# A change to a kernel

A Trainium2 kernel in raw Bass. Each change is traced through the code before it is run; then its result is given, and at the end why.

## The inputs

From the reference program:

~~~python
D_MODEL = 1024
BATCH = 1
SEQ = 128
DEPTH = 2
DEC_BATCH = 1
DEC_SEQ = 512
PAST_LEN = 128
GRID_W = 64
Q_BLOCK = 128
EPS = 1e-6
ROPE_THETA = 10000.0
H_A = 4
DH_A = 32
H_B = 4
DH_B = 64
WIN_R = 8
WIN_C = 16
H_C = 4
Q_LORA = 256
KV_LORA = 128
NOPE_C = 32
ROPE_C = 32
DV_C = 64
CONV_CH = 256
CONV_K = 31
N_BRANCH = 4
N_GROUPS = 4
EXPERTS_PER_GROUP = 4
N_EXPERTS = 16
TOP_K = 2
D_EXPERT = 256
A_QK = H_A * 2 * DH_A
A_V = H_A * 2 * DH_A
B_W = H_B * DH_B
IN_SIZES = (A_QK, A_QK, A_V, B_W, B_W, B_W, Q_LORA, KV_LORA, ROPE_C, 2 * CONV_CH)
IN_COLS = 2 * A_QK + A_V + 3 * B_W + Q_LORA + KV_LORA + ROPE_C + 2 * CONV_CH
kernel_name = 'hybrid_diffusion_prefix_step'
~~~

The reference program's inputs, by name, type and shape:

~~~text
x_prompt: float32 [1, 128, 1024]
x_sample: float32 [1, 512, 1024]
cache_a_k: float32 [1, 2, 128, 4, 64]
cache_a_v: float32 [1, 2, 128, 4, 64]
cache_b_k: float32 [1, 2, 128, 4, 64]
cache_b_v: float32 [1, 2, 128, 4, 64]
cache_c_kv: float32 [1, 2, 128, 128]
cache_c_krope: float32 [1, 2, 128, 32]
c: float32 [1, 1024]
c_ctx: float32 [1024]
norm1_g: float32 [2, 1024]
norm2_g: float32 [2, 1024]
w_ada: float32 [2, 1024, 6144]
b_ada: float32 [2, 6144]
w_in: float32 [2, 1024, 2464]
a_lambda: float32 [2, 4, 32]
a_subln_g: float32 [2, 64]
a_wo: float32 [2, 256, 1024]
b_rpb: float32 [2, 4, 15, 31]
b_wo: float32 [2, 256, 1024]
c_q_norm_g: float32 [2, 256]
c_kv_norm_g: float32 [2, 128]
c_wuq: float32 [2, 256, 256]
c_wukv: float32 [2, 128, 384]
c_wo: float32 [2, 256, 1024]
d_conv_w: float32 [2, 31, 256]
d_conv_b: float32 [2, 256]
d_ln_g: float32 [2, 256]
d_ln_b: float32 [2, 256]
d_wo: float32 [2, 256, 1024]
w_gate: float32 [2, 1024, 4096]
b_gate: float32 [2, 4096]
w_out: float32 [2, 1024, 1024]
moe_w_group: float32 [2, 1024, 4]
moe_b_group: float32 [2, 4]
moe_w_expert: float32 [2, 1024, 16]
moe_b_expert: float32 [2, 16]
moe_w1: float32 [2, 16, 1024, 512]
moe_w2: float32 [2, 16, 256, 1024]
final_norm_g: float32 [1024]
~~~

## The kernel

This version passes the check below. Parts that the changes do not touch are left out, as marked.

~~~python
import math
from contextlib import ExitStack
import concourse.bass as bass
import numpy as np
from concourse import mybir
F32 = mybir.dt.float32
F16 = mybir.dt.float16
BF16 = mybir.dt.bfloat16
I32 = mybir.dt.int32
ALU = mybir.AluOpType
ACT = mybir.ActivationFunctionType
AX_X = mybir.AxisListType.X
ds = bass.ds
P = 128
# ... lines 15 to 17 left out
CTX, LAT = 128, 512
TOK = CTX + LAT
TILES = TOK // P
EPS = 1e-6
GRID_W = 64
# ... lines 23 to 25 left out
HEADS = 4
# ... lines 27 to 45 left out
MAPS = 16
HDS = 12
class Signal:
    def __init__(self, sem, per_layer, before=0):
        self.sem, self.per_layer, self.before = sem, per_layer, before
    def __call__(self, layer, n):
        return self.sem, layer * self.per_layer + (self.before + n)
def build(nc, t):
    ctx = ExitStack()
    with ctx:
        def sb(name, shape, dt=F32):
            return ctx.enter_context(nc.sbuf_tensor(name, shape, dt))
        def sig(name, per_layer=0, before=0):
            return Signal(ctx.enter_context(nc.semaphore(name)), per_layer, before)
        xT = sb("xT", [P, KC, TOK])
        hpart = sb("hpart", [P, KC * TOK])
        hhi = hpart[:, 0:KC * TOK // 2].bitcast(F16).rearrange("p (k n) -> p k n", k=KC)
        hlo = hpart[:, KC * TOK // 2:KC * TOK].bitcast(F16).rearrange("p (k n) -> p k n", k=KC)
# ... lines 64 to 66 left out
        arena = sb("arena", [P, 23072])
        scratch = sb("scratch", [P, 4100])
        bias = sb("bias", [P, HEADS, 14, GRID_W])
        rsb = sb("rsb", [P, TOK])
        zhi = rsb[:, :].bitcast(F16).rearrange("p (c n) -> p c n", c=2)
        zlo = sb("zlo", [P, 2, TOK], F16)
        ident = sb("ident", [P, P])
# ... lines 74 to 81 left out
        rowg = sb("rowg", [P, 64 + 256 + 128])
# ... lines 83 to 92 left out
        stat = sb("stat", [P, 3, MAPS])
        cfa = sb("cfa", [P, 2, 4])
        cstat = sb("cstat", [P, 3, 10])
        ostat = sb("ostat", [P, 3, 4])
# ... lines 97 to 107 left out
        PS = ctx.enter_context(nc.psum_tensor("PS", [P, 4, 1024], F32))
        proj = arena[:, 0:TILES * TOKCOLS].rearrange("p (t n) -> p t n", t=TILES)
        AR = TILES * TOKCOLS * 2
        ab = arena[:, :].bitcast(F16)
        kThi = ab[:, AR:AR + 4608].rearrange("p (c k) -> p c k", c=6)
        kTlo = ab[:, AR + 4608:AR + 9216].rearrange("p (c k) -> p c k", c=6)
        vhi = ab[:, AR + 9216:AR + 13824].rearrange("p (c k) -> p c k", c=6)
        vlo = ab[:, AR + 13824:AR + 18432].rearrange("p (c k) -> p c k", c=6)
        qThi = ab[:, AR + 18432:AR + 22272].rearrange("p (c k) -> p c k", c=6)
        qTlo = ab[:, AR + 22272:AR + 26112].rearrange("p (c k) -> p c k", c=6)
        oThi = ab[:, 0:3840].rearrange("p (c k) -> p c k", c=6)
# ... lines 119 to 125 stand in the diff
        mlo = ab[:, AR + 21504:AR + 26624].rearrange("p (c k) -> p c k", c=KC)
        mwf = [wf[0][:, :], wf[1][:, :]] + [arena[:, 2048 * n:2048 * (n + 1)] for n in range(4)]
        mpt = [arena[:, 8192 + 1024 * n:8192 + 1024 * (n + 1)].bitcast(F16) for n in range(8)]
        mwhi = [whi[0][:, :], whi[1][:, :]] + mpt[0:4]
        mwlo = [wlo[0][:, :], wlo[1][:, :]] + mpt[4:8]
        htok = arena[:, 16384:16384 + TILES * D].rearrange("p (t n) -> p t n", t=TILES)
# ... lines 132 to 137 left out
        xtok = arena[:, 0:TILES * D].rearrange("p (t n) -> p t n", t=TILES)
        ytok = arena[:, 0:TILES * D].rearrange("p (t n) -> p t n", t=TILES)
# ... lines 140 to 156 left out
        ex = scratch[:, 0:2560].rearrange("p (s n) -> p s n", s=4)
        wmix = scratch[:, 2560:3840].rearrange("p (s n) -> p s n", s=2)
        osq = scratch[:, 3840:4096]
# ... lines 160 to 188 left out
        iota, before = rk[:, 0:P], rk[:, P:2 * P]
# ... lines 190 to 199 left out
        def pr(pair):
            return PS[:, pair, 384:1024]
        SEG = [(0, CTX), (CTX, TOK)]
        def bank(n, w=512):
            return PS[:, n // 2, 512 * (n % 2):512 * (n % 2) + w]
# ... lines 205 to 274 left out
        own_out = sig("own_out", 6 * 16)
        s_done = sig("s_done", TILES * MAPS)
        mx_ready = sig("mx_ready", TILES * MAPS)
        ex_ready = sig("ex_ready", TILES * MAPS)
        mix_ready = sig("mix_ready", TILES * 4)
        pt_done = sig("pt_done", TILES * HDS)
        pt_hi = sig("pt_hi", TILES * HDS)
        pt_ready = sig("pt_ready", TILES * HDS, 1)
        pv_done = sig("pv_done", TILES * HDS)
        rec_ready = sig("rec_ready", TILES * HDS)
        o_ready = sig("o_ready", TILES * HDS)
        ovar_ready = sig("ovar_ready", TILES)
        ostd_ready = sig("ostd_ready", TILES)
        on_ready = sig("on_ready", TILES)
        ot_done = sig("ot_done", TILES)
        ot_hi = sig("ot_hi", TILES)
        ot_ready = sig("ot_ready", TILES, 1)
# ... lines 292 to 333 left out
        def passes(pe, out, st_hi, st_lo, mv_hi, mv_lo, first, last):
            for n, (st, mv) in enumerate(((st_hi, mv_hi), (st_hi, mv_lo), (st_lo, mv_hi))):
                ins = pe.matmul(out, st, mv, start=first and n == 0, stop=last and n == 2)
            return ins
        def passes640(pe, pair, st_hi, st_lo, mv_hi, mv_lo, first, last):
            for n, (st, mv) in enumerate(((st_hi, mv_hi), (st_hi, mv_lo), (st_lo, mv_hi))):
                for a, b in SEG:
                    ins = pe.matmul(pr(pair)[:, a:b], st, mv[:, a:b], start=first and n == 0, stop=last and n == 2)
            return ins
        def loops(eng):
# ... lines 344 to 349 stand in the diff
        def _(sp):
            for dst, src in ((ident, t["k_ident"]),
                             (bandf, t["k_band"]), (crow[0:KC, :], t["c_ctx"].rearrange("(k p) -> k p", p=P)),
                             (crow[KC:2 * KC, :], t["c"].rearrange("b (k p) -> (b k) p", p=P)),
                             (crow[2 * KC:3 * KC, :], t["final_norm_g"].rearrange("(k p) -> k p", p=P)),
# ... lines 355 to 357 left out
            with sp.Fori(0, LAYERS) as l:
# ... lines 359 to 363 left out
                small = [
# ... lines 365 to 373 left out
                    (rowg[:, 0:64], t["a_subln_g"][ds(l, 1), :].partition_broadcast(P)),
                    (rowg[:, 64:320], t["c_q_norm_g"][ds(l, 1), :].partition_broadcast(P)),
                    (rowg[:, 320:448], t["c_kv_norm_g"][ds(l, 1), :].partition_broadcast(P)),
# ... lines 377 to 409 left out
                for c, (name, w) in enumerate((("cache_a_k", 256), ("cache_b_k", 256), ("cache_a_v", 256),
# ... lines 411 to 416 left out
                for name, a, n in (("new_a_k", 256, 256), ("new_a_v", C_AV, 256), ("new_b_k", 1024, 256),
# ... lines 418 to 420 left out
                    sp.dma_start(dst, proj[:, 0, a:a + n]).then_inc(own_out.sem, 16)
                sp.dma_start(t["new_c_kv"][:, ds(l, 1)].rearrange("b o s d -> (b o s) d"), proj[:, 0, C_CKV:C_CKR]
                             ).then_inc(own_out.sem, 16)
# ... lines 424 to 469 left out
            sp.wait_ge(*own_out(LAYERS - 1, 6 * 16))
# ... lines 471 to 476 left out
        def _(pe):
# ... lines 478 to 485 left out
            pe.transpose(PS[:, 1, 0:3 * KC], crow[:, :], ident[0:3 * KC, 0:3 * KC]).then_inc(cond_t.sem, 1)
# ... lines 487 to 494 left out
            with pe.Fori(0, LAYERS) as l:
# ... lines 496 to 501 left out
                pe.transpose(bank(6)[0:31, 168:228], rprow[:, :], ident[0:60, 0:60]).then_inc(par_t.sem, 1)
# ... lines 503 to 549 left out
                for (a, b), z0 in zip(SEG, (0, CTX + PAD)):
                    for c in range(2):
                        ins = pe.matmul(pr(0)[:, a:b], ones[:, :], zacc[:, c, z0:z0 + b - a], start=c == 0, stop=c == 1)
                ins.then_inc(mu_done.sem, 1)
                for c in range(2):
                    pe.wait_ge(*zsq_ready(l, c + 1))
                    for a, b in SEG:
                        ins = pe.matmul(pr(1)[:, a:b], ones[:, :], zsg[:, c, a:b], start=c == 0, stop=c == 1)
# ... lines 558 to 561 left out
                for n in range(TILES + 1):
# ... lines 563 to 568 left out
                    for c in range(4):
                        ins = pe.transpose(bank(4 + 2 * (n % 2))[:, c * P:(c + 1) * P], src[:, c * P:(c + 1) * P], ident[:, :])
                    ins.then_inc(ab_t.sem, 1)
                    if own:
                        if n >= 2:
                            pe.wait_ge(*ab_ready(l, 2 * n - 2))
                        for c in range(4):
                            ins = pe.transpose(bank(5 + 2 * (n % 2))[:, c * P:(c + 1) * P],
                                               proj[:, n, C_BQ + c * P:C_BQ + (c + 1) * P], ident[:, :])
# ... lines 578 to 581 left out
                    for c in range(0 if own else 2, 3):
                        src = cn[:, c * P:(c + 1) * P] if own else cache[:, 1024:1152]
                        ins = pe.transpose(bank(0)[:, c * P:(c + 1) * P], src, ident[:, :])
# ... lines 585 to 597 left out
                    for c in range(0 if own else 2, 4):
                        ins = pe.transpose(bank(3)[:, c * P:(c + 1) * P], qkc[:, c * P:(c + 1) * P], ident[:, :])
# ... lines 600 to 603 left out
                def score(ti, tile, m):
                    if ti or m >= 2:
                        pe.wait_ge(*ex_ready(l, ti * MAPS + m - 1))
                    if m < 8:
                        lo, n, c = 32 * (m % 4), 32, m // 4
                    else:
                        lo, n, c = 64 * (m % 2), 64, (m - 8) // 2 + 2
                    q = (slice(lo, lo + n), c, slice(tile * P, (tile + 1) * P))
                    for a, b in SEG if tile else SEG[:1]:
# ... lines 613 to 620 stand in the diff
                        src = wmix[:, hd % 2, :]
                    else:
# ... lines 623 to 629 stand in the diff
                    ins.then_inc(pt_done.sem, 1)
                def values(ti, tile, hd):
                    pe.wait_ge(*pt_ready(l, ti * HDS + hd + 1))
                    if ti or hd >= 2:
                        pe.wait_ge(*o_ready(l, ti * HDS + hd - 1))
                    kts = range(TILES) if tile else (5,)
                    for c, kt in enumerate(kts):
                        ins = passes(pe, bank(6 + hd % 2, 64), pthi[:, hd % 2, c * P:(c + 1) * P],
# ... lines 638 to 657 stand in the diff
                    for b in range(4):
                        pe.wait_ge(*w_lo(l, d2 * 4 + (V_GATE + b + 1)))
                        bhi = [oThi[:, 2 * b + k, :] if b < 3 else zhi[:, k, :] for k in range(2)]
                        blo = [oTlo[:, 2 * b + k, :] if b < 3 else zlo[:, k, :] for k in range(2)]
                        for c in range(2):
                            pe.wait_ge(*m_used(l, d2 * 8 + (2 * b + c - 1)))
# ... lines 664 to 686 left out
                for k in range(KC):
                    pe.wait_ge(*hf_ready(l, KC + k + 1))
                    for a, b in SEG:
                        ins = pe.matmul(pr(3)[0:20, a:b], wr[:, k, :], hf[:, k % 2, a:b], start=k == 0, stop=k == KC - 1)
                    if k >= 2:
                        pe.wait_ge(*htk_ready(l, k - 1))
                    for tile in range(TILES):
                        ins = pe.transpose(pr(k % 2)[:, tile * P:(tile + 1) * P], hf[:, k % 2, tile * P:(tile + 1) * P],
                                           ident[:, :])
                    ins.then_inc(hf_used.sem, 1)
                pe.wait_ge(*lg_ready(l, 1))
                for tile in range(TILES):
                    ins = pe.matmul(bank(4)[:, tile * 20:(tile + 1) * 20], lgT[:, tile * P:(tile + 1) * P],
                                    ident[0:20, 0:20], start=True, stop=True)
# ... lines 701 to 713 left out
                def turn_rows(c, j, ci, first=False):
# ... lines 715 to 717 left out
                    for k in range(KC):
                        ins = pe.transpose(PS[:, 0, k * P:(k + 1) * P], xg[j][:, k * P:(k + 1) * P], ident[:, :])
# ... lines 720 to 780 left out
        def _(act):
# ... lines 782 to 789 left out
            act.copy(schi[:, :, :], scf[:, :, :]).then_inc(cond_f.sem, 1)
            act.wait_ge(*x_odd(0, 2))
            def squares(l, n):
# ... lines 793 to 797 left out
                act.activation(rsb[:, :], rsb[:, :], ACT.Sqrt).then_inc(std_ready.sem, 1)
            def modulate(l, n):
                for k in range(KC):
# ... lines 801 to 803 left out
                    for s, (a, b) in enumerate(SEG):
                        ins = act.activation(hf[:, k % 2, a:b], tmp[:, k % 2, a:b], ACT.Identity,
                                             bias=ada[:, 24 * n + k, s:s + 1])
                    ins.then_inc(hf_ready.sem, 1)
            with act.Fori(0, LAYERS) as l:
                def high(v, j, dst=None, n=2048):
                    act.wait_ge(w_in[j].sem, l * (V_ALL // 2 * 16) + (v // 2 + 1) * 16)
                    act.copy(whi[j][:, 0:n] if dst is None else dst, wf[j][:, 0:n]).then_inc(w_hi.sem, 1)
                def high_at(i, v, j, step=2):
                    act.wait_ge(w_in[j].sem, l * (V_ALL // 2 * 16) + i * (8 * step) + (v // 2 + 1) * 16)
                    act.copy(whi[j][:, :], wf[j][:, :]).then_inc(w_hi.sem, 1)
                act.wait_ge(*params_in(l, 21 * 16))
                act.copy(wuhi[:, :], wuf[:, :]).then_inc(wu_hi.sem, 1)
                act.wait_ge(*lam_sum(l, 1))
                act.activation(lamt[:, 66:68], lamt[:, 64:66], ACT.Exp).then_inc(lam_exp.sem, 1)
# ... lines 819 to 829 left out
                for c in range(2):
                    act.wait_ge(*du_done(l, 3 + c))
                    act.activation(zsg[:, c, :], pr(2 + c), ACT.Sigmoid).then_inc(sig_ready.sem, 1)
                high(V_IN + 3, 1)
                for u in range(2, IN_UNITS):
                    n = 256 if u < IN_UNITS - 1 else 160
                    for tile in range(TILES):
                        g = (u - 2) * TILES + tile
                        act.wait_ge(*proj_done(l, g + 1))
                        act.copy(proj[:, tile, 256 * (u - 2):256 * (u - 2) + n], bank(g % 8, n)
# ... lines 840 to 846 left out
                act.activation(rsb[:, :], rsb[:, :], ACT.Sqrt).then_inc(zstd_ready.sem, 1)
                for c in range(2):
                    act.wait_ge(*zn_ready(l, c + 1))
                    act.activation(zs[:, c, :], zc[:, c, :], ACT.Silu, bias=pcol[:, PC_LB + c:PC_LB + c + 1],
# ... lines 851 to 853 left out
                for br, col in enumerate((C_AV, C_BV)):
                    act.copy(vhi[:, 1:5, 256 * br:256 * br + 256], proj[:, 1:5, col:col + 256])
                    act.copy(vhi[:, 5, 256 * br:256 * br + 256], proj[:, 0, col:col + 256])
                act.copy(vhi[:, 0, 0:512], cache[:, 512:1024]).then_inc(v_hi.sem, 1)
                act.wait_ge(*cv_var(l, 1))
                act.activation(cstat[:, 1, :], cstat[:, 0, :], ACT.Sqrt).then_inc(cv_std.sem, 1)
# ... lines 860 to 863 left out
                def turned(n, br, src, ready):
                    tk = slice(n * P, (n + 1) * P)
                    act.mul(qThi[:, 2 * br:2 * br + 2, tk], src[:, 0:256].rearrange("p (c n) -> p c n", c=2), SCALE[br])
                    act.copy(kThi[:, 2 * br:2 * br + 2, cols(n)], src[:, 256:512].rearrange("p (c n) -> p c n", c=2)
                             ).then_inc(ready.sem, 1)
                for n in range(TILES + 1):
# ... lines 870 to 874 left out
                    else:
                        act.wait_ge(*ab_t(l, 11))
                        act.copy(kThi[:, 0:4, cols(n)], bank(6).rearrange("p (c n) -> p c n", c=4)
# ... lines 878 to 882 left out
                    act.copy(cThi[:, lo:384], bank(0)[:, lo:384]).then_inc(cT_hi.sem, 1)
# ... lines 884 to 888 left out
                    if own:
                        act.copy(qkc[:, 0:256], bank(1, 256))
                    krope = proj[:, n, C_CKR:C_CKR + 32] if own else cache[:, 1152:1184]
                    qk = qkc[:, 256:512].rearrange("p (h n) -> p h n", h=4)
                    act.copy(qk[:, :, 0:32], kv[:, :, 0:32])
                    act.copy(qk[:, :, 32:64], krope.rearrange("p (o n) -> p o n", o=1).to_broadcast([P, 4, 32]))
                    act.copy(vhi[:, kt, 512:768].rearrange("p (h n) -> p h n", h=4), kv[:, :, 32:96]
                             ).then_inc(qkc_raw.sem, 1)
                    act.wait_ge(*c_t(l, n + 1))
                    if own:
                        turned(n, 2, bank(3), c_hi)
# ... lines 900 to 943 stand in the diff
                    high(V_GATE + j, j)
                with act.Fori(0, KC // 2) as d2:
                    for b in range(4):
                        for c in range(2):
                            act.wait_ge(*g_done(l, d2 * 8 + (2 * b + c + 1)))
                            act.wait_ge(*m_used(l, d2 * 8 + (2 * b + c - 1)))
                            act.activation(sg[:, c, :], pr(c), ACT.Sigmoid,
                                           bias=pcol[:, ds(d2 * 2 + (PC_BG + 8 * b + c), 1)]).then_inc(g_ready.sem, 1)
                        high_at(d2, V_GATE + 2 + b, b % 2, 4)
                    for c in range(2):
                        act.wait_ge(*m_ready(l, d2 * 2 + (c + 1)))
                        act.copy(mhi[:, ds(d2 * 2 + c, 1), :].rearrange("p o n -> p (o n)"), macc[:, c, :]
# ... lines 956 to 963 left out
                act.activation(ex5[:, :, :], ex5[:, :, :], ACT.Exp).then_inc(rexp_ready.sem, 1)
# ... lines 965 to 967 left out
                def part_high(c, j, ci, q, first=False):
# ... lines 969 to 971 left out
                    act.copy(mwhi[3 * j + q], mwf[3 * j + q]).then_inc(mw_hi.sem, 1)
                def rows_high(c, j, first=False):
# ... lines 974 to 976 left out
                    act.copy(hshi[j], PS[:, 0, :].rearrange("p (k n) -> p k n", k=KC)).then_inc(hs_hi.sem, 1)
# ... lines 978 to 982 left out
                def act_high(c, j, first=False):
# ... lines 984 to 986 left out
                    act.mul(athi[j], bank(4 + j, 256).rearrange("p (c n) -> p c n", c=2), A_SCALE
                            ).then_inc(at_hi.sem, 1)
                def rows_back(c, j, par, row):
# ... lines 990 to 992 left out
                    act.copy(ybuf[j], PS[:, 3, :]).then_inc(my_ready.sem, 1)
# ... lines 994 to 1023 left out
        def _(pool):
            with pool.Fori(0, LAYERS) as l:
                def low(count, j, dst=None, n=2048):
# ... lines 1027 to 1029 left out
                    pool.tensor_tensor(lo, wf[j][:, 0:n], hi, ALU.subtract).then_inc(w_lo.sem, 1)
# ... lines 1031 to 1076 left out
        def _(dve):
# ... lines 1078 to 1101 left out
            dve.tensor_copy(gfin[:, :], PS[:, 1, 2 * KC:3 * KC]).then_inc(cond_ready.sem, 1)
            def root(l, n):
                dve.wait_ge(*sq_used(l, KC * (n + 1)))
                dve.tensor_scalar(rsb[:, :], pr(2), 1.0 / D, EPS, ALU.mult, ALU.add).then_inc(var_ready.sem, 1)
# ... lines 1106 to 1132 left out
            def bc(ap, shape):
                return ap.to_broadcast(shape)
            with dve.Fori(0, LAYERS) as l:
# ... lines 1136 to 1157 left out
                dve.tensor_tensor(wulo[:, :], wuf[:, :], wuhi[:, :], ALU.subtract).then_inc(wu_ready.sem, 1)
# ... lines 1159 to 1162 left out
                nlam = lamt[:, 69:70]
# ... lines 1164 to 1217 left out
                dve.tensor_scalar(rsb[:, :], pr(1), 1.0 / CONV_CH, EPS, ALU.mult, ALU.add).then_inc(zvar_ready.sem, 1)
# ... lines 1219 to 1228 left out
                ins = dve.tensor_tensor(zlo[:, :, :], zs[:, :, :], zhi[:, :, :], ALU.subtract).then_inc(z_split.sem, 1)
# ... lines 1230 to 1252 left out
                def rotate(src, out, tile, heads):
# ... lines 1254 to 1256 left out
                    dve.tensor_tensor(r1, src, bc(c, [P, heads, 32]), ALU.mult)
                    for half in range(2):
                        for a in range(2):
                            o = 16 * a + 8 * half
                            i = 16 * a + 8 * (1 - half)
                            dve.tensor_tensor(r2[:, :, o:o + 8], src[:, :, i:i + 8],
                                              bc(sinb[:, tile - 1:tile, o:o + 8], [P, heads, 8]), ALU.mult)
# ... lines 1264 to 1268 left out
                def turned(n, br, src, ready):
                    tk = slice(n * P, (n + 1) * P)
                    b2 = slice(2 * br, 2 * br + 2)
                    dve.scalar_tensor_tensor(out=qTlo[:, b2, tk], in0=src[:, 0:256].rearrange("p (c n) -> p c n", c=2),
                                             scalar=SCALE[br], in1=qThi[:, b2, tk], op0=ALU.mult, op1=ALU.subtract)
                    dve.tensor_tensor(kTlo[:, b2, cols(n)], src[:, 256:512].rearrange("p (c n) -> p c n", c=2),
                                      kThi[:, b2, cols(n)], ALU.subtract).then_inc(ready.sem, 1)
                for n in range(TILES + 1):
# ... lines 1277 to 1284 left out
                    if own:
                        if n:
                            dve.wait_ge(*cn_t(l, n))
                        for a, b, r, g in ((0, 256, n, 64), (256, 384, 5 + n, 320)):
                            ins = dve.scalar_tensor_tensor(out=cn[:, a:b], in0=proj[:, n, C_CQ + a:C_CQ + b],
                                                           scalar=cstat[:, 2, r:r + 1], in1=rowg[:, g:g + b - a],
                                                           op0=ALU.mult, op1=ALU.mult)
                        if n == 0:
                            dve.drain()
                            ins = dve.scalar_tensor_tensor(out=proj[:, 0, C_CKV:C_CKR], in0=proj[:, 0, C_CKV:C_CKR],
                                                           scalar=cstat[:, 2, 5:6], in1=rowg[:, 320:448],
# ... lines 1296 to 1300 left out
                    else:
                        dve.nop().then_inc(cn_ready.sem, 1)
                        dve.wait_ge(*ab_hi(l, 11))
                        dve.tensor_tensor(kTlo[:, 0:4, cols(n)], bank(6).rearrange("p (c n) -> p c n", c=4),
                                          kThi[:, 0:4, cols(n)], ALU.subtract).then_inc(ab_ready.sem, 1)
                    dve.wait_ge(*cT_hi(l, n + 1))
                    lo = 0 if own else 256
                    dve.tensor_tensor(cTlo[:, lo:384], bank(0)[:, lo:384], cThi[:, lo:384], ALU.subtract
# ... lines 1309 to 1311 left out
                    dve.tensor_tensor(vlo[:, kt, 512:768].rearrange("p (h n) -> p h n", h=4),
                                      bank(2, 384).rearrange("p (h n) -> p h n", h=4)[:, :, 32:96],
                                      vhi[:, kt, 512:768].rearrange("p (h n) -> p h n", h=4), ALU.subtract
# ... lines 1315 to 1319 left out
                    else:
                        dve.nop().then_inc(qkc_ready.sem, 1)
                    dve.wait_ge(*c_hi(l, n + 1))
                    if own:
                        turned(n, 2, bank(3), c_ready)
# ... lines 1325 to 1385 stand in the diff
                            dve.drain()
                            dve.wait_ge(*b_done(l, d2 * 8 + (2 * b + c + 1)))
                            dve.wait_ge(*g_ready(l, d2 * 8 + (2 * b + c + 1)))
                            dst = mt[:, c, :] if b else macc[:, c, :]
                            dve.tensor_tensor(dst, pr(2 + c), sg[:, c, :], ALU.mult).then_inc(m_used.sem, 1)
# ... lines 1391 to 1395 left out
                    for c in range(2):
                        dve.wait_ge(*m_hi(l, d2 * 2 + (c + 1)))
                        dve.tensor_tensor(mlo[:, ds(d2 * 2 + c, 1), :].rearrange("p o n -> p (o n)"), macc[:, c, :],
                                          mhi[:, ds(d2 * 2 + c, 1), :].rearrange("p o n -> p (o n)"), ALU.subtract
                                          ).then_inc(m_split.sem, 1)
                def residual(k, pair, gate, ready):
                    for s, (a, b) in enumerate(SEG):
                        xk = xT[:, ds(k, 1), a:b].rearrange("p o n -> p (o n)")
                        ins = dve.scalar_tensor_tensor(out=xk, in0=pr(pair)[:, a:b],
# ... lines 1405 to 1415 left out
                dve.tensor_scalar(lgT, pr(3)[0:20, :], rbias[:, 0:1], None, ALU.add).then_inc(lg_ready.sem, 1)
# ... lines 1417 to 1419 left out
                def col(n, shape):
                    return bc(rcol[:, n, :].rearrange("p (t o) -> p t o", o=1), shape)
                T4 = [P, TILES, 4]
                def first_max(src, out, n):
                    dve.tensor_reduce(rcol[:, n, :], src, AX_X, ALU.max)
# ... lines 1425 to 1427 left out
                    dve.tensor_tensor(out, out, bc(tie[:, :].rearrange("p (o n) -> p o n", o=1), T4), ALU.mult)
                    dve.drain()
                    dve.tensor_reduce(rcol[:, 7, :], out, AX_X, ALU.max)
# ... lines 1431 to 1436 left out
                dve.tensor_tensor(ex5[:, :, 0:4], lg, col(0, T4), ALU.subtract)
                w16 = rw[:, :, 0:16].rearrange("p t (g e) -> p t g e", g=4)
                for g in range(4):
                    dve.tensor_tensor(rw[:, :, 4 * g:4 * g + 4], route[:, :, 4 + 4 * g:8 + 4 * g],
                                      bc(oh[:, :, g:g + 1], T4), ALU.mult)
                dve.drain()
                dve.tensor_reduce(sel, rw[:, :, 0:16].rearrange("p t (g e) -> p t e g", g=4), AX_X, ALU.add)
# ... lines 1444 to 1448 left out
                dve.tensor_tensor(ex5[:, :, 4], rcol[:, 2, :], rcol[:, 1, :], ALU.subtract).then_inc(rmax_ready.sem, 1)
                dve.wait_ge(*rexp_ready(l, 1))
                dve.tensor_reduce(rcol[:, 3, :], ex5[:, :, 0:4], AX_X, ALU.add)
# ... lines 1452 to 1455 left out
                dve.reciprocal(rcol[:, 3, :], rcol[:, 5, :])
# ... lines 1457 to 1539 left out
                def part_low(c, j, q):
                    dve.wait_ge(mw_hi.sem, b * 6 + (c * 3 + (q + 1)))
                    dve.tensor_tensor(mwlo[3 * j + q], mwf[3 * j + q], mwhi[3 * j + q], ALU.subtract).then_inc(mw_lo.sem, 1)
# ... lines 1543 to 1651 left out
~~~

## The check

Each version is built for the chip and then run in the instruction-level simulator with its race detector on. The run must end, and the outputs must be finite and agree with the reference within bounds. A version can fail by a data race, a semaphore race, a deadlock, NaN or inf, wrong values, a read of memory that it has not written, or a refusal by the build. The simulator fills memory that was never written with NaN and refuses most reads of bytes that still belong to an earlier tile.

## Change 1, to the kernel above

~~~diff
--- before.py
+++ after.py
@@ -119,7 +119,7 @@
         oTlo = ab[:, 3840:7680].rearrange("p (c k) -> p c k", c=6)
         pthi = ab[:, 7680:8960].rearrange("p (s k) -> p s k", s=2)
         ptlo = ab[:, 8960:10240].rearrange("p (s k) -> p s k", s=2)
-        otok = arena[:, 5120:5888]
+        otok = arena[:, 5120:6656].rearrange("p (s n) -> p s n", s=2)
         wohi = ab[:, AR:AR + 8192].rearrange("p (b c n) -> p b c n", b=4, c=2)
         wolo = ab[:, AR + 8192:AR + 16384].rearrange("p (b c n) -> p b c n", b=4, c=2)
         mhi = ab[:, AR + 16384:AR + 21504].rearrange("p (c k) -> p c k", c=KC)
@@ -344,6 +344,13 @@
             b, m, before = (eng.value_load(loopi[0:1, n:n + 1], min_val=0, max_val=LAYERS * (PAIRS + 1) if n != 1 else PAIRS)
                             for n in range(3))
             return b, m, before, b + before + 1
+        ORDER = (1, 2, 3, 4, 0)
+        HEADS_ALL = TILES * HDS
+        def head(g):
+            if not 0 <= g < HEADS_ALL:
+                return None
+            ti, hd = divmod(g, HDS)
+            return ti, ORDER[ti], hd, ((2 * hd, 2 * hd + 1) if hd < 4 else (hd + 4,))
         def keytile(tile):
             return tile if tile else 5
         @block.sync
@@ -613,8 +620,6 @@
                         k = (slice(lo, lo + n), c, slice(a, b) if tile else slice(TOK, TOK + P))
                         ins = passes(pe, pr(m % 2)[:, a:b], qThi[q], qTlo[q], kThi[k], kTlo[k], True, True)
                     ins.then_inc(s_done.sem, 1)
-                def maps(hd):
-                    return (2 * hd, 2 * hd + 1) if hd < 4 else (hd + 4,)
                 def turn(ti, tile, hd):
                     if hd < 4:
                         pe.wait_ge(*mix_ready(l, ti * 4 + hd + 1))
@@ -623,7 +628,7 @@
                         pe.wait_ge(*ex_ready(l, ti * MAPS + hd + 5))
                         src = ex[:, hd % 4, :]
                     pe.wait_ge(*pt_ready(l, ti * HDS + hd))
-                    if hd == 0:
+                    if ti and hd == 3:
                         pe.wait_ge(*ot_ready(l, ti))
                     for c in range(TILES if tile else 1):
                         ins = pe.transpose(pr(2)[:, c * P:(c + 1) * P], src[:, c * P:(c + 1) * P], ident[:, :])
@@ -638,20 +643,22 @@
                                      ptlo[:, hd % 2, c * P:(c + 1) * P], vhi[:, kt, hd * 64:(hd + 1) * 64],
                                      vlo[:, kt, hd * 64:(hd + 1) * 64], c == 0, c == len(kts) - 1)
                     ins.then_inc(pv_done.sem, 1)
-                for ti, tile in enumerate((1, 2, 3, 4, 0)):
-                    for step in range(HDS + 2):
-                        if step < HDS:
-                            for m in maps(step):
-                                score(ti, tile, m)
-                        if 1 <= step <= HDS:
-                            turn(ti, tile, step - 1)
-                        if step >= 2:
-                            values(ti, tile, step - 2)
-                    pe.wait_ge(*on_ready(l, ti + 1))
-                    pe.wait_ge(*pt_ready(l, (ti + 1) * HDS))
-                    for c in range(6):
-                        ins = pe.transpose(PS[:, 2, c * P:(c + 1) * P], otok[:, c * P:(c + 1) * P], ident[:, :])
-                    ins.then_inc(ot_done.sem, 1)
+                for g in range(-1, HEADS_ALL + 3):
+                    if head(g - 1):
+                        turn(*head(g - 1)[:3])
+                    if head(g + 1):
+                        for m in head(g + 1)[3]:
+                            score(*head(g + 1)[:2], m)
+                    if head(g - 2):
+                        values(*head(g - 2)[:3])
+                    if head(g - 3) and head(g - 3)[2] == HDS - 1:
+                        ti = head(g - 3)[0]
+                        pe.wait_ge(*o_ready(l, (ti + 1) * HDS))
+                        pe.wait_ge(*on_ready(l, ti + 1))
+                        pe.wait_ge(*pt_ready(l, min(g, HEADS_ALL)))
+                        for c in range(6):
+                            ins = pe.transpose(PS[:, 2, c * P:(c + 1) * P], otok[:, ti % 2, c * P:(c + 1) * P], ident[:, :])
+                        ins.then_inc(ot_done.sem, 1)
                 with pe.Fori(0, KC // 2) as d2:
                     pe.wait_ge(*ot_ready(l, TILES))
                     pe.wait_ge(*z_split(l, 1))
@@ -900,44 +907,47 @@
                     else:
                         act.copy(kThi[:, 4:6, cols(n)], bank(3)[:, 256:512].rearrange("p (c n) -> p c n", c=2)
                                  ).then_inc(c_hi.sem, 1)
-                for ti, tile in enumerate((1, 2, 3, 4, 0)):
-                    nk = TOK if tile else P
-                    for step in range(HDS + 2):
-                        if step < HDS:
-                            for m in ((2 * step, 2 * step + 1) if step < 4 else (step + 4,)):
-                                old = (m - 4) % MAPS
-                                oti = ti - (m < 4)
-                                if oti >= 0:
-                                    if old < 8:
-                                        act.wait_ge(*mix_ready(l, oti * 4 + old // 2 + 1))
-                                    else:
-                                        act.wait_ge(*pt_done(l, oti * HDS + old - 4 + 1))
-                                act.wait_ge(*mx_ready(l, ti * MAPS + m + 1))
-                                act.activation(ex[:, m % 4, 0:nk], pr(m % 2)[:, 0:nk], ACT.Exp,
-                                               bias=stat[:, 0, m:m + 1], accum_out=stat[:, 1, m:m + 1]
-                                               ).then_inc(ex_ready.sem, 1)
-                        if 1 <= step <= HDS:
-                            hd = step - 1
-                            act.wait_ge(*pt_done(l, ti * HDS + hd + 1))
-                            if ti or hd >= 2:
-                                act.wait_ge(*pv_done(l, ti * HDS + hd - 1))
-                            act.copy(pthi[:, hd % 2, 0:nk], pr(2)[:, 0:nk]).then_inc(pt_hi.sem, 1)
-                        if step >= 2:
-                            hd = step - 2
-                            m = 2 * hd if hd < 4 else hd + 4
-                            act.wait_ge(*pv_done(l, ti * HDS + hd + 1))
-                            act.wait_ge(*rec_ready(l, ti * HDS + hd + 1))
-                            if ti and hd == 0:
-                                act.wait_ge(*ot_done(l, ti))
-                            act.mul(otok[:, hd * 64:(hd + 1) * 64], bank(6 + hd % 2, 64), stat[:, 2, m:m + 1]
-                                    ).then_inc(o_ready.sem, 1)
-                    act.wait_ge(*ovar_ready(l, ti + 1))
-                    act.activation(ostat[:, 1, :], ostat[:, 0, :], ACT.Sqrt).then_inc(ostd_ready.sem, 1)
-                    act.wait_ge(*ot_done(l, ti + 1))
-                    if ti == 0:
-                        act.wait_ge(*own_out(l, 6 * 16))
-                    act.copy(oThi[:, :, tile * P:(tile + 1) * P], PS[:, 2, 0:768].rearrange("p (c n) -> p c n", c=6)
-                             ).then_inc(ot_hi.sem, 1)
+                for g in range(0, HEADS_ALL + 3):
+                    if head(g):
+                        ti, tile, hd, ms = head(g)
+                        nk = TOK if tile else P
+                        for m in ms:
+                            old = (m - 4) % MAPS
+                            oti = ti - (m < 4)
+                            if oti >= 0:
+                                if old < 8:
+                                    act.wait_ge(*mix_ready(l, oti * 4 + old // 2 + 1))
+                                else:
+                                    act.wait_ge(*pt_done(l, oti * HDS + old - 4 + 1))
+                            act.wait_ge(*mx_ready(l, ti * MAPS + m + 1))
+                            act.activation(ex[:, m % 4, 0:nk], pr(m % 2)[:, 0:nk], ACT.Exp,
+                                           bias=stat[:, 0, m:m + 1], accum_out=stat[:, 1, m:m + 1]
+                                           ).then_inc(ex_ready.sem, 1)
+                    if head(g - 1):
+                        ti, tile, hd, ms = head(g - 1)
+                        nk = TOK if tile else P
+                        act.wait_ge(*pt_done(l, g))
+                        if g >= 3:
+                            act.wait_ge(*pv_done(l, g - 2))
+                        act.copy(pthi[:, hd % 2, 0:nk], pr(2)[:, 0:nk]).then_inc(pt_hi.sem, 1)
+                    if head(g - 2):
+                        ti, tile, hd, ms = head(g - 2)
+                        act.wait_ge(*pv_done(l, g - 1))
+                        act.wait_ge(*rec_ready(l, g - 1))
+                        if ti >= 2 and hd == 0:
+                            act.wait_ge(*ot_done(l, ti - 1))
+                        act.mul(otok[:, ti % 2, hd * 64:(hd + 1) * 64], bank(6 + hd % 2, 64), stat[:, 2, ms[0]:ms[0] + 1]
+                                ).then_inc(o_ready.sem, 1)
+                    if head(g - 2) and head(g - 2)[2] == 6:
+                        act.wait_ge(*ovar_ready(l, head(g - 2)[0] + 1))
+                        act.activation(ostat[:, 1, :], ostat[:, 0, :], ACT.Sqrt).then_inc(ostd_ready.sem, 1)
+                    if head(g - 3) and head(g - 3)[2] == HDS - 1:
+                        ti, tile = head(g - 3)[:2]
+                        act.wait_ge(*ot_done(l, ti + 1))
+                        if ti == 0:
+                            act.wait_ge(*own_out(l, 6 * 16))
+                        act.copy(oThi[:, :, tile * P:(tile + 1) * P], PS[:, 2, 0:768].rearrange("p (c n) -> p c n", c=6)
+                                 ).then_inc(ot_hi.sem, 1)
                 for b in range(WO_UNITS):
                     high(V_WO + b, b % 2, dst=wohi[:, b, :, :].rearrange("p k n -> p (k n)"))
                 for j in range(2):
@@ -1325,61 +1335,70 @@
                     else:
                         dve.tensor_tensor(kTlo[:, 4:6, cols(n)], bank(3)[:, 256:512].rearrange("p (c n) -> p c n", c=2),
                                           kThi[:, 4:6, cols(n)], ALU.subtract).then_inc(c_ready.sem, 1)
-                for ti, tile in enumerate((1, 2, 3, 4, 0)):
-                    nk = TOK if tile else P
-                    for step in range(HDS + 2):
-                        if step < HDS:
-                            for m in ((2 * step, 2 * step + 1) if step < 4 else (step + 4,)):
-                                dve.wait_ge(*s_done(l, ti * MAPS + m + 1))
-                                if 8 <= m < 12 and tile:
-                                    s0 = 6 - 2 * (tile - 1)
-                                    dve.tensor_tensor(pr(m % 2)[:, CTX:TOK], pr(m % 2)[:, CTX:TOK],
-                                                      bias[:, m - 8, s0:s0 + 8, :].rearrange("p r c -> p (r c)"), ALU.add)
-                                    dve.drain()
-                                dve.tensor_reduce(stat[:, 0, m:m + 1], pr(m % 2)[:, 0:nk], AX_X, ALU.max, negate=True
-                                                  ).then_inc(mx_ready.sem, 1)
-                        if 1 <= step <= HDS:
-                            hd = step - 1
-                            dve.wait_ge(*pt_hi(l, ti * HDS + hd + 1))
-                            dve.tensor_tensor(ptlo[:, hd % 2, 0:nk], pr(2)[:, 0:nk], pthi[:, hd % 2, 0:nk], ALU.subtract
-                                              ).then_inc(pt_ready.sem, 1)
-                        if step < HDS:
-                            m = 2 * step if step < 4 else step + 4
-                            nm = 2 if step < 4 else 1
-                            dve.wait_ge(*ex_ready(l, ti * MAPS + m + nm))
-                            dve.reciprocal(stat[:, 2, m:m + nm], stat[:, 1, m:m + nm]).then_inc(rec_ready.sem, 1)
-                            if step < 4:
+                for g in range(-1, HEADS_ALL + 3):
+                    if head(g + 1):
+                        ti, tile, hd, ms = head(g + 1)
+                        nk = TOK if tile else P
+                        for m in ms:
+                            dve.wait_ge(*s_done(l, ti * MAPS + m + 1))
+                            if 8 <= m < 12 and tile:
+                                s0 = 6 - 2 * (tile - 1)
+                                dve.tensor_tensor(pr(m % 2)[:, CTX:TOK], pr(m % 2)[:, CTX:TOK],
+                                                  bias[:, m - 8, s0:s0 + 8, :].rearrange("p r c -> p (r c)"), ALU.add)
                                 dve.drain()
-                                dve.scalar_tensor_tensor(out=cfa[:, 0, step:step + 1], in0=stat[:, 1, m:m + 1],
-                                                         scalar=nlam, in1=stat[:, 2, m + 1:m + 2],
-                                                         op0=ALU.mult, op1=ALU.mult)
-                                dve.drain()
-                                if step >= 2:
-                                    dve.wait_ge(*pt_done(l, ti * HDS + step - 1))
-                                dve.scalar_tensor_tensor(out=wmix[:, step % 2, 0:nk], in0=ex[:, (m + 1) % 4, 0:nk],
-                                                         scalar=cfa[:, 0, step:step + 1], in1=ex[:, m % 4, 0:nk],
-                                                         op0=ALU.mult, op1=ALU.add).then_inc(mix_ready.sem, 1)
-                    dve.wait_ge(*o_ready(l, (ti + 1) * HDS))
-                    oa = otok[:, 0:256].rearrange("p (h n) -> p h n", h=4)
-                    dve.tensor_tensor(osq, otok[:, 0:256], otok[:, 0:256], ALU.mult)
-                    dve.drain()
-                    dve.tensor_reduce(ostat[:, 2, :], osq.rearrange("p (h n) -> p h n", h=4), AX_X, ALU.add)
-                    dve.drain()
-                    dve.tensor_scalar(ostat[:, 0, :], ostat[:, 2, :], 1.0 / 64, EPS, ALU.mult, ALU.add
-                                      ).then_inc(ovar_ready.sem, 1)
-                    dve.wait_ge(*ostd_ready(l, ti + 1))
-                    dve.reciprocal(ostat[:, 2, :], ostat[:, 1, :])
-                    dve.drain()
-                    dve.tensor_tensor(oa, oa, bc(ostat[:, 2, :].rearrange("p (h o) -> p h o", o=1), [P, 4, 64]), ALU.mult)
-                    dve.drain()
-                    dve.tensor_tensor(oa, oa, bc(rowg[:, 0:64].rearrange("p (o n) -> p o n", o=1), [P, 4, 64]), ALU.mult
-                                      ).then_inc(on_ready.sem, 1)
-                    dve.wait_ge(*ot_hi(l, ti + 1))
-                    if ti == 0:
-                        dve.wait_ge(*own_out(l, 6 * 16))
-                    dve.tensor_tensor(oTlo[:, :, tile * P:(tile + 1) * P],
-                                      PS[:, 2, 0:768].rearrange("p (c n) -> p c n", c=6),
-                                      oThi[:, :, tile * P:(tile + 1) * P], ALU.subtract).then_inc(ot_ready.sem, 1)
+                            dve.tensor_reduce(stat[:, 0, m:m + 1], pr(m % 2)[:, 0:nk], AX_X, ALU.max, negate=True
+                                              ).then_inc(mx_ready.sem, 1)
+                    if head(g - 1):
+                        ti, tile, hd, ms = head(g - 1)
+                        nk = TOK if tile else P
+                        dve.wait_ge(*pt_hi(l, g))
+                        dve.tensor_tensor(ptlo[:, hd % 2, 0:nk], pr(2)[:, 0:nk], pthi[:, hd % 2, 0:nk], ALU.subtract
+                                          ).then_inc(pt_ready.sem, 1)
+                    if head(g):
+                        ti, tile, hd, ms = head(g)
+                        nk = TOK if tile else P
+                        m, nm = ms[0], len(ms)
+                        dve.wait_ge(*ex_ready(l, ti * MAPS + m + nm))
+                        dve.reciprocal(stat[:, 2, m:m + nm], stat[:, 1, m:m + nm]).then_inc(rec_ready.sem, 1)
+                        if hd < 4:
+                            dve.drain()
+                            dve.scalar_tensor_tensor(out=cfa[:, 0, hd:hd + 1], in0=stat[:, 1, m:m + 1],
+                                                     scalar=nlam, in1=stat[:, 2, m + 1:m + 2],
+                                                     op0=ALU.mult, op1=ALU.mult)
+                            dve.drain()
+                            if hd >= 2:
+                                dve.wait_ge(*pt_done(l, ti * HDS + hd - 1))
+                            dve.scalar_tensor_tensor(out=wmix[:, hd % 2, 0:nk], in0=ex[:, (m + 1) % 4, 0:nk],
+                                                     scalar=cfa[:, 0, hd:hd + 1], in1=ex[:, m % 4, 0:nk],
+                                                     op0=ALU.mult, op1=ALU.add).then_inc(mix_ready.sem, 1)
+                    if head(g - 2) and head(g - 2)[2] in (5, 7):
+                        ti, _, hd, _ = head(g - 2)
+                        oa = otok[:, ti % 2, 0:256].rearrange("p (h n) -> p h n", h=4)
+                        if hd == 5:
+                            dve.wait_ge(*o_ready(l, ti * HDS + 4))
+                            dve.tensor_tensor(osq, otok[:, ti % 2, 0:256], otok[:, ti % 2, 0:256], ALU.mult)
+                            dve.drain()
+                            dve.tensor_reduce(ostat[:, 2, :], osq.rearrange("p (h n) -> p h n", h=4), AX_X, ALU.add)
+                            dve.drain()
+                            dve.tensor_scalar(ostat[:, 0, :], ostat[:, 2, :], 1.0 / 64, EPS, ALU.mult, ALU.add
+                                              ).then_inc(ovar_ready.sem, 1)
+                        else:
+                            dve.wait_ge(*ostd_ready(l, ti + 1))
+                            dve.reciprocal(ostat[:, 2, :], ostat[:, 1, :])
+                            dve.drain()
+                            dve.tensor_tensor(oa, oa, bc(ostat[:, 2, :].rearrange("p (h o) -> p h o", o=1), [P, 4, 64]),
+                                              ALU.mult)
+                            dve.drain()
+                            dve.tensor_tensor(oa, oa, bc(rowg[:, 0:64].rearrange("p (o n) -> p o n", o=1), [P, 4, 64]),
+                                              ALU.mult).then_inc(on_ready.sem, 1)
+                    if head(g - 3) and head(g - 3)[2] == HDS - 1:
+                        ti, tile = head(g - 3)[:2]
+                        dve.wait_ge(*ot_hi(l, ti + 1))
+                        if ti == 0:
+                            dve.wait_ge(*own_out(l, 6 * 16))
+                        dve.tensor_tensor(oTlo[:, :, tile * P:(tile + 1) * P],
+                                          PS[:, 2, 0:768].rearrange("p (c n) -> p c n", c=6),
+                                          oThi[:, :, tile * P:(tile + 1) * P], ALU.subtract).then_inc(ot_ready.sem, 1)
                 with dve.Fori(0, KC // 2) as d2:
                     for b in range(4):
                         for c in range(2):
~~~

### Trace

1. Hunks in order.
 - Hunk 1: `otok` grows from arena columns 5120:5888 to 5120:6656, two slots of 768.
 - Hunk 2: adds `ORDER`, `HEADS_ALL` = 60 and `head(g)`, which gives (ti, tile, hd, maps).
 - Hunk 3: drops `maps`.
 - Hunk 4: in `turn`, the wait on `ot_ready(l, ti)` moves from `hd == 0` to `ti and hd == 3`.
 - Hunk 5: PE runs one loop over g = -1..62 in the order turn(g-1), score(g+1), values(g-2), then output transposes into `PS[:, 2, 0:768]` when head g-3 has hd 11.
 - Hunk 6: ACT runs g = 0..62: exp(g), `pthi`(g-1), `otok` mul(g-2), Sqrt after hd 6, `oThi` copy when head g-3 has hd 11.
 - Hunk 7: DVE runs g = -1..62: max(g+1), `ptlo`(g-1), reciprocal and mix(g), normalisation in two parts at hd 5 and 7, then `oTlo` when head g-3 has hd 11.

2. The arena. IN_COLS is 2464, less the 512 conv columns, so TOKCOLS is 1952 and AR = 19520. AR + 26624 = 46144 = 2 × 23072, which agrees with the arena. `otok` now ends at 6656. `ptlo` ends at f16 10240, or f32 5120, where `otok` starts, so the neighbours do not overlap. Slot 1 covers 5888:6656, columns 32:800 of `proj` tile 3. The DMA to `new_*` reads `proj[:, 0, ...]`, columns 0:1952, so it does not meet slot 1. The other printed readers of tile 3 (transposes, `vhi` copies) belong to the stage before attention. Slot 1 is first written at ti = 1, g = 14, after ti 0's values have run. The pool reads are left out, so nothing is claimed of them.

3. Does the slot reuse hold? ACT writes slot ti % 2 and waits `if ti >= 2 and hd == 0: act.wait_ge(*ot_done(l, ti - 1))`. For ti = 2 that is one completion, tile 0's transposes, the last readers of slot 0. For ti = 4, three completions cover tile 2. This closes. `osq` and `ostat` have DVE and ACT as users in a chain: `ovar_ready`, Sqrt, `ostd_ready`. The DVE's hd 5 part waits `o_ready(l, ti * HDS + 4)`, the muls of heads 0..3, which are exactly `otok` columns 0:256.

4. First trips, for deadlock. PE g = -1 scores maps 0 and 1 with no wait. DVE g = -1 makes maxima 0 and 1. ACT g = 0 exponentiates them. PE g = 0 scores maps 2 and 3, which wait `ex_ready` 1 and 2, both from ACT g = 0. DVE g = 0 takes maxima 2, 3, then mix 0. PE g = 1 turns head 0 after `mix_ready` 1. ACT g = 1 exponentiates maps 2, 3, then waits `pt_done` 1. DVE g = 1 takes the maxima of head 2, whose scores PE issues after turn 0; `ptlo` 0 follows. PE g = 2 reaches values(0), which waits one `ptlo`, made by DVE g = 1. No cycle appears.

5. Middle trips. Exp of head 12 reuses `ex` slots 0 and 1, so old maps are 12 and 13, and the waits are `pt_done` 9 and 10, turned by PE at g = 9 and 10. Head 13 waits `pt_done` 11 and 12; the latter is turned by PE at g = 12, before ACT needs it at g = 13. The normalisation runs DVE g = 7, ACT Sqrt g = 8, DVE g = 9. PE's output block for ti 0 at g = 14 waits `o_ready` 12 (ACT g = 13) and `on_ready` 1 (DVE g = 9). These orders are satisfiable.

6. PSUM pair 2, the shared buffer. `pr(2)` is `PS[:, 2, 384:1024]`; the output transposes cover `PS[:, 2, 0:768]`. Columns 384:768 are common, and both banks 4 and 5 are shared. At g = 14 the PE runs turn(13), that is ti 1, hd 1, then score(15), values(12), then the output block. Its wait `pt_ready(l, min(g, HEADS_ALL))` is 14, the `ptlo` of heads 0..13, so turn 13's readers have finished. The transposes into pair 2 are safe against what came before.

7. What may follow the output block? At g = 15 the first PE work is `turn(*head(14)[:3])`, that is ti = 1, hd = 2. The condition `if ti and hd == 3` is false, so there is no wait on `ot_ready`. That wait arrives only at g = 16, for head 15. Is hd 2 held by something else? It waits `mix_ready(l, ti * 4 + hd + 1)` = 7 and `pt_ready(l, 14)`.

8. Where are those increments made? `pt_ready` 14 is `ptlo` of head 13, at DVE g = 14, and PE has already passed that wait in the output block. `mix_ready` 7 is the mix of head 14, also at DVE g = 14, in `if head(g)`. Its waits are `ex_ready` for maps 4 and 5 of ti 1 and `pt_done(l, 13)`. In that same DVE trip, the read `PS[:, 2, 0:768]` for `oTlo` stands after the mix, behind `ot_hi(l, 1)`. So neither wait implies that `oTlo`, or even ACT's copy, has read the transposes.

9. ACT at g = 14: exp(14), `pthi`(13), mul(12), then `act.wait_ge(*ot_done(l, ti + 1))` and the `oThi` copy out of `PS[:, 2, 0:768]`. ACT can begin only once PE's transposes finish, and PE's very next instructions are turn 14's writes to `PS[:, 2, 384:1024]`. Head 14's `ex_ready` comes before the copy in ACT's own order, so it does not help. For ti = 0 ACT also waits `own_out` 6 × 16, and DVE does too, which can widen the gap.

10. Could the turn wait indirectly on the readers? Between the output block and turn 14 the PE has no other instruction, and score(16) comes after the turn. The PE write to columns 384:768 is therefore unordered with ACT's copy and with DVE's subtract. The same happens for ti = 2, 3 and 4 at g = 27, 39 and 51. The Trainium skill's PSUM page says that TensorE writing while ScalarE or VectorE reads one bank × quadrant raises `PSUM_COLLISION`, and asks for semaphore guarding by bank. All 128 partitions are used here, so quadrants do not separate them.

11. Remaining places. In `values`, `bank(6 + hd % 2)` is reused after `o_ready` of two heads before. `wmix` for hd ≥ 2 waits the turn of hd - 2. At the tail, g = 62 serves ti = 4 with `min(g, 60)`, and PE then waits `ot_ready(l, TILES)` before using `oThi`. Nothing else breaks.

12. Ranking. One fault: the wait sits one head late, so turn hd 2 overwrites pair 2 while ACT and DVE still have to read it. No wait orders the accesses on any schedule, and no earlier deadlock or refusal was found. If the overwrite landed first, values would also be wrong, but the race detector should report the unordered access first. The forecast is a data race on PSUM banks 4 and 5 at ti = 1.

Verdict before the run: it fails with a data race (chance of passing: 4 in 100).

### Result

The version failed with a data race.

~~~text
PsumBankConflict: PSUM bank conflict (core 0): Activation READ(PS) and the earlier PE WRITE(PS) both use PSUM bank 4, partitions 0-31, and nothing orders them: the earlier instruction is PE instruction #3111 and engine Activation is only synchronized with PE instructions through #3110.
Prior Instruction I-3235 :  PE Matmult wait:S[pt_ready]>=R[PE_tmp_3222] out=[dt.float32@PS_set+2432:[[4096, 128], [1, 128]]] in=[dt.float32@ident_set:[[128, 128], [1, 128]], dt.float32@scratch_set+2560:[[4100, 128], [1, 128]]] start_tensor_calc=True stop_tensor_calc=True is_transpose=True tile_size=(128, 128) tile_position=(0, 0) 
Current Instruction I-7078 : ACT TensorCopy wait:S[own_out]>=R[Activation_tmp_7075] out=[dt.float16@arena_set+128:[[46144, 128], [640, 6], [1, 128]]] in=[dt.float32@PS_set+2048:[[4096, 128], [1, 768]]]  update:S[ot_hi]++1
~~~

## Trying a fix

Steps 7 to 10 found it. PE instruction #3111, the overwrite of bank 4 reading `scratch` column 2560 (`wmix` slot 0), is turn 14; the Activation read updating `ot_hi` is the `oThi` copy. The `ot_ready` wait must stand at hd 2.

~~~diff
--- before.py
+++ after.py
@@ -629,5 +629,5 @@
                         src = ex[:, hd % 4, :]
                     pe.wait_ge(*pt_ready(l, ti * HDS + hd))
-                    if ti and hd == 3:
+                    if ti and hd == 2:
                         pe.wait_ge(*ot_ready(l, ti))
                     for c in range(TILES if tile else 1):
~~~

Turn 14 now waits for `ot_ready(l, 1)`, made by the `oTlo` subtract after `ot_hi`, so both readers finish first; turns 26, 38 and 50 likewise. The new risk is deadlock: that subtract ends DVE trip 14 and needs PE only through trip 14, whose scores and output block precede turn 14. Left-out pool reads of `proj` tile 3 are the remaining doubt about `otok` slot 1. Chance of passing: 90 in 100.

The patched version passed the check.

The pass bears out the moved wait and reports no race or deadlock; the patched version was not run on a chip. The patch cures the fault: `turn` 14 waits for both readers. It gives up the overlap of that turn with the two reads. The end of PE's output block, waiting on `ot_ready(l, ti + 1)`, would serve too.

## Why change 1 failed

The rule is in the code: the next writer of pair 2 must wait for both of its readers. The kernel before the change put that wait at `hd == 0`, the first turn after the output block; in the new order the first turn is `hd` 2.

A chip would be harmed (not run): the turn can overwrite columns not yet copied, and the skill's PSUM page says a TensorE write meeting a ScalarE read in one bank and quadrant raises `PSUM_COLLISION`.

The trace in hindsight. The forecast of a data race was right. Step 7 decided it, by finding the first turn after the output block; steps 8 and 9 hold too, and show that no other wait covers the readers.

Step 2 took `TOKCOLS` as 1952 although its definition is left out; `AR + 26624` = 46144 and the message's row of 46144 fit it. It also left open the Pool reads; the patched version's pass shows that no race is reported there for the second `otok` slot. The deadlock check in steps 4 and 5 is supported by that same pass. The repeats at `g` 27, 39 and 51 follow from the code; the failing run stopped at the first one. Step 3 writes tile 0 and tile 2 where the code has `ti` 0 and `ti` 2, which by `ORDER` are tiles 1 and 3; its counts stand. No second fault showed.

To carry over. When a software pipeline is flattened across tiles, recount which instruction is the first to rewrite a shared region after the data that its readers need, and see that a wait for those readers stands at that instruction or before it; where no other wait covers them, a wait one head later leaves that first write unordered.
